# A change to a kernel

A Trainium2 kernel in raw Bass. Each change is traced through the code before it is run; then its result is given, and at the end why.

## The inputs

From the reference program:

~~~python
D_MODEL = 1024
BATCH = 1
SEQ = 256
DEPTH = 2
DA_HEADS = 4
DA_HEAD_DIM = 64
DA_WIDTH = DA_HEADS * 2 * DA_HEAD_DIM
CONV_CH = 512
CONV_WIDTH = 31
SB_HEADS = 8
SB_HEAD_DIM = 64
SB_WIDTH = SB_HEADS * SB_HEAD_DIM
N_BRANCH = 3
Q_BLOCK = 128
ROPE_THETA = 10000.0
MAX_POS_OFFSET = 1024
EPS = 1e-6
NEG_INF = -1e30
IN_SIZES = (DA_WIDTH, DA_WIDTH, DA_WIDTH, 2 * CONV_CH, SB_WIDTH, SB_WIDTH, SB_WIDTH, N_BRANCH * D_MODEL)
IN_COLS = sum(IN_SIZES)
IN_SPLITS = tuple(int(v) for v in np.cumsum(IN_SIZES)[:-1])
N_EXPERTS = 64
TOP_K = 8
N_GROUPS = 8
TOPK_GROUPS = 4
EXPERT_FF = 256
SHARED_FF = 256
ROUTED_SCALE = 2.5
EXPERT_BLOCK = 128
ROPE_THETA_2 = 500000.0
NEG = -1e30
GROUP_WIDTH = D_MODEL // 4
D_MIX = 4 * GROUP_WIDTH
MLA_HEADS = 4
MLA_NOPE = 64
MLA_ROPE = 32
MLA_QK = MLA_NOPE + MLA_ROPE
MLA_V = GROUP_WIDTH // MLA_HEADS
MLA_Q_RANK = 256
MLA_KV_RANK = 128
CONV_WIDTH_2 = 3
SG_CHUNK = 128
SG_GROUPS = 4
SG_GDIM = GROUP_WIDTH // SG_GROUPS
MOBA_HEADS = 4
def setup_inputs(seed=0):
    out = dict(first_inputs(seed))
    for name, value in second_inputs(seed + 1).items():
        if name != "x":
            out[name + "_2"] = value
    return out
def setup_inputs(seed=0):
    import zlib
    import numpy as np
    out = dict(_drawn_inputs(seed))
    spreads = {}
    factors = {'norm_mix_g': 3.433,
     'qn_g': 4.321,
     'kn_g': 6.071,
     'lam_q1': 3.756,
     'lam_k1': 5.643,
     'subln_g': 3.95,
     'b_dw': 4.658,
     'conv_ln_g': 5.285,
     'conv_ln_b': 8.0,
     'b_proj_b': 4.709,
     'mla_q_norm_g_2': 8.0,
     'mla_kv_norm_g_2': 8.0,
     'mla_q_g_2': 8.0,
     'mla_k_nope_g_2': 8.0,
     'mla_k_rope_g_2': 8.0,
     'sg_ln_g_2': 3.977,
     'sg_ln_b_2': 8.0,
     'moba_q_g_2': 8.0,
     'moba_k_g_2': 8.0}
    for name, (base, spread) in spreads.items():
        noise = np.random.default_rng([zlib.crc32(name.encode()), seed]).standard_normal(out[name].shape)
        drawn = base * np.exp(spread * noise) if base else spread * noise
        out[name] = __import__('jax').numpy.asarray(drawn.astype(out[name].dtype))
    for name, factor in factors.items():
        out[name] = (out[name] * factor).astype(out[name].dtype)
    return out
~~~

## The kernel

This version passes the check below. Parts that the changes do not touch are left out, as marked.

~~~python
from contextlib import ExitStack
import math
import numpy as np
import concourse.bass as bass
from concourse import mybir
F32 = mybir.dt.float32
I32 = mybir.dt.int32
BF16 = mybir.dt.bfloat16
F32R = mybir.dt.float32r
ALU = mybir.AluOpType
ACT = mybir.ActivationFunctionType
AX = mybir.AxisListType
P = 128
T = 2
SEQ = T * P
D = 1024
KT = D // P
DEPTH = 2
EPS = 1e-6
NEG = -1e30
CHUNK = 512
RING = 4
BANKS = 8
DA_HEADS, DA_HD = 4, 64
SB_HEADS, SB_HD = 8, 64
CONV_CH, TAPS = 512, 31
CT = CONV_CH // P
N_EXPERTS, N_GROUPS, TOPK_GROUPS, TOP_K, FF = 64, 8, 4, 8, 256
PER_GROUP = N_EXPERTS // N_GROUPS
ROUTED_SCALE = 2.5
UNROLL = 4
PAIRS = UNROLL // 2
SLOTS = 64
ROUNDS = SEQ // SLOTS - 1
EXTRA = SEQ * TOP_K // SLOTS
MAX_BLOCKS = N_EXPERTS + EXTRA
BLOCK_COLS = MAX_BLOCKS + 2 * UNROLL
PARTS = 3
# ... lines 39 to 47 left out
MLA_H, MLA_NOPE, MLA_ROPE, MLA_QK = 4, 64, 32, 96
MOBA_H, MOBA_HD, MOBA_ROT = 4, 64, 16
SG_G, GW = 4, 256
# ... lines 51 to 59 left out
    def __init__(self, sem, per_layer=1, credit=0):
        self.sem, self.n, self.credit = sem, per_layer, credit
    def at(self, layer, k=1):
# ... lines 63 to 90 left out
def bank_plan(names, psum, sems, before, use=Use):
# ... lines 92 to 102 left out
    full = [Signal(sems[0][b], fulls[b], before[0][b]) for b in range(BANKS)]
    free = [Signal(sems[1][b], frees[b], before[1][b]) for b in range(BANKS)]
    uses = {name: use(psum[b], full[b], free[b], kf, ke) for name, b, kf, ke in places}
    return uses, full, free
def broadcast(ap, axis, n):
    a = ap.unsqueeze(axis)
    shape = list(a.shape)
    shape[axis] = n
    return a.to_broadcast(shape)
def constants(nc, A, K, scratch, sem):
# ... lines 113 to 118 left out
    at = [0]
    def sb(*shape, dt=F32):
        n = int(np.prod(shape))
        piece = scratch[:, at[0]:at[0] + n]
        at[0] += n
        piece = piece if dt == F32 else piece.bitcast(dt)
        return piece.rearrange("p (a b) -> p a b", b=shape[1]) if len(shape) == 2 else piece
# ... lines 126 to 142 left out
    def pool_part(pool):
        nc.gpsimd.memset(K.pairs_before[:], 0)
        pool.drain().then_inc(from_pool, 1)
        for (first, count, _), theta, dim in zip(ROPES, (10000.0, 500000.0, 500000.0), (64, 32, 16)):
            for i in range(count):
                value = float(np.float32(theta) ** np.float32(-2.0 * i / dim))
                last = nc.gpsimd.memset(inv[:, first + i:first + i + 1], value)
        last.then_inc(from_pool, 1)
# ... lines 151 to 200 left out
        for first, count, which in ROPES:
# ... lines 202 to 255 left out
    if place in MOD_NEXT:
# ... lines 257 to 274 left out
        + [x for t in range(T) for x in branch_groups(2, 0, t)] + mod_groups("half", layer)
# ... lines 276 to 290 left out
def chunks_1(layer):
    first, following = layer == 0, layer + 1 < DEPTH
# ... lines 293 to 305 left out
def load_chunk_2(sp, A, K, l, name, s):
# ... lines 307 to 309 left out
    else:
        _, col, n, _ = next(c for c in CHUNKS_2 if c[0] == name)
        src = A["w_in_2"][l:l + 1, :, col:col + n].rearrange("a (p k) n -> p (a k) n", k=KT)
    for half in (slice(P // 2, P), slice(0, P // 2)) if name == "n0" else (slice(0, P),):
        sp.dma_start(K.slots[s][half, :, 0:n], src[half]).then_inc(K.slot_filled[s], 16)
def first_block(nc, A, K):
    ds = bass.ds
    with ExitStack() as ctx:
        def sb(name, shape, dt=F32):
            return ctx.enter_context(nc.sbuf_tensor(name, shape, dt))
        def sem(name):
            return ctx.enter_context(nc.semaphore(name))
# ... lines 322 to 334 left out
        mod_col = sb("mod_col", [P, 4, KT])
# ... lines 336 to 377 left out
        place_64 = sb("place_64", [P, T, 2, N_EXPERTS])
        place = sb("place", [P, T, 2, BLOCK_COLS])
# ... lines 380 to 386 stand in the diff
        extra_hot = sb("extra_hot", [P, ROUNDS, EXTRA])
        extra_any = sb("extra_any", [P, EXTRA])
# ... lines 389 to 391 left out
        sig_h = sb("sig_h", [P, T, FF])
        act_h = sb("act_h", [P, T, FF])
        act_t = sb("act_t", [P, T, 2, P])
        mod_buffers = [b[:].rearrange("p t n -> p (t n)") for b in (sig_h, act_h)] + [act_t[:].rearrange("p t f n -> p (t f n)")]
        mod_part = {c: mod_buffers[(c if c < MOD_FIRST else c - MOD_FIRST) % 3] for c in range(MOD_CHUNKS + MOD_FIRST)}
        z_flat = z[:].rearrange("p h n -> p (h n)")
        e1 = z_flat[:, 0:8 * SEQ].rearrange("p (h n) -> p h n", h=8)
        e0 = z_flat[:, 8 * SEQ:8 * SEQ + 8 * P].rearrange("p (h n) -> p h n", h=8)
# ... lines 400 to 402 left out
        yc_t = kc_t
        yb_t = conv
# ... lines 405 to 425 stand in the diff
        groups = [groups_1(layer) for layer in range(DEPTH)]
        uses_of, full, free = bank_plan([(layer, g) for layer in range(DEPTH) for g in groups[layer]], K.psum,
# ... lines 428 to 467 left out
        sh_h_done, sh_sig_ready, sh_act_ready, sh_turned, sh_act_t_ready, sh_done = (
            signal(f"shared_{n}", T) for n in ("h_done", "sigmoid_ready", "act_ready", "act_turned", "act_t_ready", "w2_done"))
        count_done, more_ready, index_done = signal("count_done"), signal("more_ready"), signal("index_done")
        extra_ready, place_t_ready, list_done = signal("extra_ready"), signal("place_t_ready"), signal("list_done")
# ... lines 472 to 480 stand in the diff
        y_bank = [[B[0]["=moe_y", t, h].tile for h in range(2)] for t in range(T)]
        h_bank, x_bank, o_bank, o_bank2 = (B[0][n].tile for n in ("-moe_h", "-moe_x", ("-moe_o", 0), ("-moe_o", 1)))
        o_banks = [o_bank, o_bank2]
        x_banks = [x_bank, o_bank]
        at_slot_weight = 3 * P
        sh_bank = [h_bank, x_bank]
        sh_turn_bank = [o_bank2, x_bank]
# ... lines 488 to 490 left out
        def blocks_before(eng, l):
            before = [eng.value_load(K.pairs_before[0:1, i, ds(l, 1)], min_val=0, max_val=DEPTH * MAX_BLOCKS // UNROLL)
                      for i in range(PAIRS)] if l > 0 else [0] * PAIRS
            def pairs(it, i):
                return before[0] + before[1] + it * PAIRS + (i + 1)
            def nth(it, j):
# ... lines 497 to 503 stand in the diff
            return last_turn, second, no_second
        const_sync, const_pool, const_vector, const_scalar, const_tensor = constants(nc, A, K, z_flat, sem)
        block = ctx.enter_context(nc.Block())
        @block.sync
        def _(sp):
            const_sync(sp)
            sp.sem_inc(h_done, PAIRS)
            sp.sem_inc(x_out.sem, T)
            def expert13(l, e, s):
                for i, name in enumerate(("w1", "w3")):
                    sp.dma_start(K.slots[s][:, 4 * i:4 * i + 4, :].rearrange("p k n -> p (k n)"),
                                 A[name][ds(l, 1), ds(e, 1)].rearrange("a b (p k) n -> p (a b k n)", k=KT))\
# ... lines 516 to 539 left out
            for l in range(DEPTH):
# ... lines 541 to 544 left out
                for name, s, before, reader in loads[l]:
                    if before is None and l > 0:
                        sp.wait_ge(h_done, pairs_before[0] + pairs_before[1] + PAIRS)
                    elif before is not None and before[0] == "mod_dve":
                        sp.wait_ge(dve_parts.sem, dve_parts.at(l, before[1] - DVE_CHUNKS[0] + 1))
                    elif before is not None:
                        sp.wait_ge(B[l][before].full, B[l][before].full_at(l))
# ... lines 552 to 556 left out
                    elif key in ("gt", "ug", "ua", "qa", "ka", "qc", "kc", "va", "vc"):
                        col = COLS_1[key] + (name[1] * D + name[2] * CHUNK if key == "gt" else 0)
# ... lines 559 to 592 left out
                for e in range(UNROLL):
                    before = loads[l][len(loads[l]) - RING + e][3]
                    if before is None:
                        sp.wait_ge(sh_h_done.sem, sh_h_done.at(l, T))
                    elif before[0] == "mod_dve":
                        sp.wait_ge(dve_parts.sem, dve_parts.at(l, before[1] - DVE_CHUNKS[0] + 1))
                    else:
                        sp.wait_ge(B[l][before].full, B[l][before].full_at(l))
# ... lines 601 to 607 left out
                if l + 1 < DEPTH:
                    sp.wait_ge(chosen_ready.sem, chosen_ready.at(l))
                    sp.sem_inc(wait_carrier, 1)
                    load_mod_params(ds(l + 1, 1))
                    load_conv_params(ds(l + 1, 1))
                    load_other_params(ds(l + 1, 1))
# ... lines 614 to 620 stand in the diff
                    sp.wait_ge(h_done, pairs(it, i))
                    sp.sem_inc(wait_carrier, 1)
                    for b, e in enumerate(experts):
                        expert13(l, e, 2 * i + b)
                    sp.wait_ge(o_done, nth(it, 2 * (i - PAIRS) + 1))
# ... lines 626 to 628 left out
                with sp.Fori(1, last_turn) as it:
                    for i in range(PAIRS):
# ... lines 631 to 636 left out
            for s in range(RING):
                sp.wait_ge(h_done, pairs_before[0] + pairs_before[1] + PAIRS)
# ... lines 639 to 661 left out
        def _(pe):
# ... lines 663 to 701 left out
            for l in range(DEPTH):
                def mod(place):
                    for what, c in mod_steps(place, l):
# ... lines 705 to 718 left out
                        else:
                            for half in range(2):
                                own = slice(64 * half, 64 * half + 64)
# ... lines 722 to 727 left out
                                mm = nc.tensor.matmul(bank[own, :], share, mod_part[c + half], start=True, stop=True,
                                                      skip_group_check=True)
# ... lines 730 to 751 left out
                    branch_gate(i, h, t)
                    branch_y(i, h, t)
                def by_rows(name):
# ... lines 755 to 761 stand in the diff
                    w = chunk(name, l)
                    for i in range(2):
                        columns((name, i), l, w, i, first)
                by_columns("ug", first=True)
# ... lines 766 to 768 left out
                nc.tensor.transpose(bank[:, 0:TAPS * CT], dw_rows[:], K.ident[0:TAPS * CT, 0:TAPS * CT])
                n_rows = 3 * CT + KT
                nc.tensor.transpose(bank[:, TAPS * CT:TAPS * CT + n_rows], ch_rows[:], K.ident[0:n_rows, 0:n_rows])\
# ... lines 772 to 805 left out
                for i in range(2):
                    bank = begin(("oc", i), l)
                    for j in range(2):
                        for par in range(2):
                            c = 2 * i + j
                            col = (2 * c + par) * SB_HD
# ... lines 812 to 818 left out
                for w in range(2):
                    for i in range(2):
                        bank = begin(("qkT", w, i), l)
                        for j in range(2):
                            for t in range(T):
                                col = w * 512 + (2 * i + j) * P
# ... lines 825 to 862 left out
                for t in range(T):
                    bank = begin(("oa", t), l)
                    for h in range(DA_HEADS):
                        col = slice(h * P, (h + 1) * P)
# ... lines 867 to 979 left out
                    nc.tensor.matmul(out, K.minus_slots[e64, :], extra_round[e64, :], start=False, stop=True)
                for t in range(T):
# ... lines 982 to 1013 stand in the diff
                        pe.wait_ge(w2_filled[2 * i + b], uses(it, i) * 16)
                    for h in range(2):
                        for f in range(2):
                            for b in range(2):
                                mm = nc.tensor.matmul(o_banks[h][b * SLOTS:(b + 1) * SLOTS, :],
                                                      turned[:, i, f, b * SLOTS:(b + 1) * SLOTS],
                                                      w2_slots[2 * i + b][:, f, h * CHUNK:(h + 1) * CHUNK],
                                                      start=(f == 0), stop=(f == 1), skip_group_check=True)
                        mm.then_inc(o_done, 1)
                def last_add():
                    pe.wait_ge(slot_of_ready, pairs(last_turn, second))
                    for t in range(T):
                        for h in range(2):
                            if t == 0:
                                pe.wait_ge(o_ready, nth(last_turn, 2 * second + h))
                            for c in range(HALVES):
                                mm = nc.tensor.matmul(y_bank[t][h][:], slot_of[:, PAIRS, t * P:(t + 1) * P],
                                                      o_parts[:, c, h * CHUNK:(h + 1) * CHUNK],
                                                      start=False, stop=True, skip_group_check=True)
                        mm.then_inc(y_done.sem, 1)
                def pair_add(it, i):
                    pe.wait_ge(slot_of_ready, pairs(it, i))
                    for h in range(2):
                        pe.wait_ge(o_ready, nth(it, 2 * i + h))
                        for t in range(T):
                            for c in range(HALVES):
                                nc.tensor.matmul(y_bank[t][h][:], slot_of[:, i % PAIRS, t * P:(t + 1) * P],
# ... lines 1041 to 1083 stand in the diff
        def _(act):
            def full_of(name, l):
                act.wait_ge(B[l][name].full, B[l][name].full_at(l))
# ... lines 1087 to 1110 left out
            def copy_out(name, l, dst, src, last=None, scale=1.0):
                nc.scalar.activation(dst, src, ACT.Copy, scale=scale).then_inc(B[l][name].free, 1)
            const_scalar(act)
            for l in range(DEPTH):
# ... lines 1115 to 1226 left out
                for t in range(T):
                    act.wait_ge(sh_h_done.sem, sh_h_done.at(l, t + 1))
                    nc.scalar.activation(sig_h[:, t, :], sh_bank[t][:, 0:FF], ACT.Sigmoid).then_inc(sh_sig_ready.sem, 1)
                for t in range(T):
                    act.wait_ge(sh_turned.sem, sh_turned.at(l, t + 1))
                    nc.scalar.activation(act_t[:, t], sh_turn_bank[t][:, 0:2 * P].rearrange("p (f n) -> p f n", f=2), ACT.Copy)\
                        .then_inc(sh_act_t_ready.sem, 1)
                act.wait_ge(index_done.sem, index_done.at(l))
                nc.scalar.activation(place_t, h_bank[:, 0:T * P].rearrange("p (t n) -> p t n", t=T), ACT.Copy)\
# ... lines 1236 to 1242 stand in the diff
                def copy_turned(it, i):
                    act.wait_ge(turn_done, pairs(it, i))
                    nc.scalar.activation(turned[:, i], o_bank2[:, 0:2 * P].rearrange("p (f n) -> p f n", f=2), ACT.Copy)\
                        .then_inc(turned_ready, 1)
                def o_split(it, i):
                    for h in range(2):
# ... lines 1249 to 1268 stand in the diff
            v = nc.vector
            def full_of(name, l):
                dve.wait_ge(B[l][name].full, B[l][name].full_at(l))
                return B[l][name].tile
            def norm_x(i, l):
                for t in range(T):
# ... lines 1275 to 1277 left out
                    v.tensor_scalar(K.xn[:, t, :], K.x[:, t, :], std[:, t:t + 1], None, ALU.mult)
# ... lines 1279 to 1292 left out
            for l in range(DEPTH):
# ... lines 1294 to 1308 left out
                def mod_columns(i):
                    pair = slice(2 * i, 2 * i + 2)
# ... lines 1311 to 1333 left out
                def merge(i, h, half):
# ... lines 1335 to 1344 left out
                    if i == 1:
                        for j in range(2):
                            own = slice(j * SEQ, (j + 1) * SEQ)
# ... lines 1348 to 1359 left out
                if l == 0:
                    mod(0, 2)
                if l == 0:
# ... lines 1363 to 1369 stand in the diff
                for i in range(2):
                    bank = full_of(("ua", i), l)
# ... lines 1372 to 1377 left out
                v.scalar_tensor_tensor(sp_[:].rearrange("p h n -> p (h n)"), z_flat, 0.0,
# ... lines 1379 to 1403 left out
                v.tensor_reduce(lam_s[:], lam_p[:], AX.X, ALU.add).then_inc(lam_s_ready.sem, 1)
# ... lines 1405 to 1483 left out
                v.tensor_reduce(oa_std[:], sq, AX.X, ALU.add).then_inc(oa_sq_ready.sem, 1)
# ... lines 1485 to 1497 left out
                v.tensor_tensor(conv[:], conv[:], broadcast(bank[:, 0:SEQ], 1, CT), ALU.subtract).then_inc(B[l]["cmean"].free, 1)
# ... lines 1499 to 1522 left out
                for t in range(T):
                    for h in range(2):
                        col = slice(h * CHUNK, (h + 1) * CHUNK)
                        bank = full_of(("wo", h, t), l)
                        v.tensor_tensor(y_tmp[:], bank[:], gate[:, 0, col], ALU.mult).then_inc(B[l]["wo", h, t].free, 1)
# ... lines 1528 to 1546 left out
                for t in range(T):
                    other, own = broadcast(g_score[:, t, :], 1, N_GROUPS), broadcast(g_score[:, t, :], 2, N_GROUPS)
# ... lines 1549 to 1631 left out
                v.tensor_tensor(K.pairs_before_f[:, 1, ds(l + 1, 1)], turns_f[:, 5:6], K.pairs_before_f[:, 1, one], ALU.add)
                dve.drain()
                v.tensor_copy(K.pairs_before[:], K.pairs_before_f[:])
                def split_weights(own):
                    slot_w = place[:, :, 1, own]
                    for c in range(PARTS):
                        v.tensor_copy(weight_parts[:, :, own, c], slot_w)
                        dve.drain()
# ... lines 1640 to 1686 stand in the diff
                    dve.drain().then_inc(slot_of_ready, 1)
                def o_split(it, i):
                    own = slot_weight[:, i % PAIRS:i % PAIRS + 1]
                    for h in range(2):
                        dve.wait_ge(o_done, nth(it, 2 * i + h))
                        v.scalar_tensor_tensor(o_gated[h], o_banks[h][:], own, gate[:, 1, h * CHUNK:(h + 1) * CHUNK], ALU.mult,
                                               ALU.mult).then_inc(o_gated_ready, 1)
                    for h in range(2):
                        col = slice(h * CHUNK, (h + 1) * CHUNK)
                        dve.wait_ge(o_first_ready, nth(it, 2 * i + h))
# ... lines 1697 to 1726 stand in the diff
                    mod_columns(0)
                for t in range(T):
                    dve.wait_ge(y_done.sem, y_done.at(l, t + 1))
                    for h in range(2):
                        col = slice(h * CHUNK, (h + 1) * CHUNK)
                        v.tensor_tensor(K.x[:, t, col], K.x[:, t, col], y_bank[t][h][:], ALU.add)\
# ... lines 1733 to 1748 left out
def second_block(nc, A, K, out, banks_before, slots_before):
    ds = bass.ds
    with ExitStack() as ctx:
        def sb(name, shape, dt=F32):
            return ctx.enter_context(nc.sbuf_tensor(name, shape, dt))
        def sem(name):
            return ctx.enter_context(nc.semaphore(name))
# ... lines 1756 to 1804 left out
        B, _, _ = bank_plan(GROUPS_2, K.psum, (K.bank_full, K.bank_free), banks_before)
# ... lines 1806 to 1810 left out
        for i, name in enumerate(names):
# ... lines 1812 to 1817 left out
            last = [readers[j] for j in range(s, len(names), RING) if readers[j]][-1]
# ... lines 1819 to 1842 left out
        def _(sp):
            sp.sem_inc(x_out.sem, T)
            sp.sem_inc(vn_ready.sem, 1)
            for l in range(DEPTH):
                for name, s, before, last in loads:
                    if before is None and l > 0:
                        sp.wait_ge(B[last].full, B[last].full_before(l))
                    elif before is not None:
                        sp.wait_ge(B[before].full, B[before].full_at(l))
# ... lines 1852 to 1877 left out
        def _(pe):
# ... lines 1879 to 1898 left out
            for l in range(DEPTH):
# ... lines 1900 to 1944 left out
                nc.tensor.transpose(bank[:, 6:6 + SG_G], sb_rows[:], K.ident[0:SG_G, 0:SG_G]).then_inc(B["vec"].full, 1)
# ... lines 1946 to 1994 left out
                for t in range(T):
                    bank = begin(("o", t), l)
                    for r in range(HEADS_2):
                        if r < MLA_H:
                            col, values = r * 64, lambda b, r=r: kv_nat[:, b, r, 64:128]
                        else:
                            head = 2 * ((r - MLA_H) % 2) + (r - MLA_H) // 2
                            col, values = (MLA_H + head) * 64, lambda b, head=head: seg("mv", GW)[:, b, head * 64:(head + 1) * 64]
# ... lines 2003 to 2018 left out
        def _(act):
# ... lines 2020 to 2022 left out
            def copy_out(name, l, dst, src):
                nc.scalar.activation(dst, src, ACT.Copy).then_inc(B[name].free, 1)
            def pairs(bank):
                return bank[:].rearrange("p (c n) -> p c n", c=2)
            for l in range(DEPTH):
# ... lines 2028 to 2042 left out
                def natural(name):
                    _, _, n, place = next(c for c in CHUNKS_2 if c[0] == name)
# ... lines 2045 to 2122 left out
        def _(dve):
# ... lines 2124 to 2153 left out
            for l in range(DEPTH):
# ... lines 2155 to 2243 left out
                for r0, groups in ((0, [("sm1", 0), ("sm1", 1)]), (MLA_H, [("sb1", 0), ("sb1", 1)])):
                    if r0:
                        src = full_of("sm0", l)[:].rearrange("p (h n) -> p h n", h=4)
                        v.tensor_tensor(e0[:, 0:4, :], src, broadcast(K.causal_neg[:], 1, 4), ALU.add).then_inc(B["sm0"].free, 1)
# ... lines 2248 to 2306 left out
                for t in range(T):
                    for h in range(2):
                        col = slice(h * CHUNK, (h + 1) * CHUNK)
                        bank = full_of(("wo", h, t), l)
                        v.tensor_tensor(K.x[:, t, col], K.x[:, t, col], bank[:], ALU.add).then_inc(B["wo", h, t].free, 1)
# ... lines 2312 to 2314 left out
def build(nc, A, out):
    with ExitStack() as ctx:
        K = Kept()
        def keep(name, shape, dt=F32):
            return ctx.enter_context(nc.sbuf_tensor(name, shape, dt))
        K.x = keep("x_tokens", [P, T, D])
        with nc.sbuf_tensor("xn", [P, T, D], F32) as K.xn:
            pass
        K.o_parts = keep("o_parts", [P, HALVES, D], F32R)
        K.h_t = keep("h_t", [P, KT, SEQ])
        ring = keep("weight_ring", [P, RING, KT, CHUNK])
        K.slots = [ring[:, s] for s in range(RING)]
        K.ident = keep("ident", [P, P])
        K.ident_half = keep("ident_half", [P, 64])
        K.token_row = keep("token_row", [P, SEQ], BF16)
        K.ones = keep("ones", [P, P])
        K.mean_conv = keep("mean_conv", [P, P])
        K.causal_neg = keep("causal_neg", [P, P])
        K.strict_neg = keep("strict_neg", [P, P])
        K.strict_01 = keep("strict_01", [P, P])
        K.tail = keep("tail", [P, P])
        K.head = keep("head", [P, P])
        K.lower8 = keep("lower8", [P, N_GROUPS, N_GROUPS])
        K.eps = keep("eps", [P, 1])
        K.lam_init = keep("lam_init", [P, DEPTH])
        K.lam_rest = keep("lam_rest", [P, DEPTH])
        K.sin = keep("sin", [P, T, N_FREQ])
        K.cos = keep("cos", [P, T, N_FREQ])
        K.c_act = keep("c_act", [P, KT])
        K.ramp = keep("ramp", [P, SLOTS + 1])
        K.part = keep("part", [P, 1])
        K.strict_twice = keep("strict_twice", [P, 2, N_EXPERTS])
        K.part_share = keep("part_share", [P, 1])
        K.minus_slots = keep("minus_slots", [P, P])
        K.full_rounds = keep("full_rounds", [P, ROUNDS])
        K.table = keep("block_table", [P, BLOCK_COLS], I32)
        K.turns = keep("turns", [P, 3, DEPTH], I32)
        K.pairs_before = keep("pairs_before", [P, PAIRS, DEPTH + 1], I32)
        K.pairs_before_f = keep("pairs_before_f", [P, PAIRS, DEPTH + 1])
        psum = ctx.enter_context(nc.psum_tensor("banks", [P, BANKS, 512], F32))
        K.psum = [psum[:, b] for b in range(BANKS)]
        K.bank_full, K.bank_free = ([ctx.enter_context(nc.semaphore(f"bank{b}_{what}")) for b in range(BANKS)]
                                    for what in ("full", "free"))
        K.slot_filled = [ctx.enter_context(nc.semaphore(f"slot{s}_filled")) for s in range(RING)]
# ... lines 2359 to 2380 left out
~~~

## The check

Each version is built for the chip and then run in the instruction-level simulator with its race detector on. The run must end, and the outputs must be finite and agree with the reference within bounds. A version can fail by a data race, a semaphore race, a deadlock, NaN or inf, wrong values, a read of memory that it has not written, or a refusal by the build. The simulator fills memory that was never written with NaN and refuses most reads of bytes that still belong to an earlier tile.

## Change 1, to the kernel above

~~~diff
--- before.py
+++ after.py
@@ -380,7 +380,7 @@
         weight_parts = sb("weight_parts", [P, T, BLOCK_COLS, PARTS], BF16)
         pair_weights = sb("pair_weights", [P, PAIRS, T, 2 * PARTS + 2], BF16)
         slot_token = sb("slot_token", [P, PAIRS])
-        slot_weight = sb("slot_weight", [P, PAIRS])
+        slot_weight = sb("slot_weight", [P, PAIRS + 1])
         more = sb("more", [P, ROUNDS + 1])
         more_below = sb("more_below", [P, ROUNDS + 1])
         extra_at = sb("extra_at", [P, ROUNDS + 1])
@@ -405,21 +405,24 @@
         merged_t = qk[:].rearrange("p t n -> p (t n)").rearrange("p (k n) -> p k n", k=KT)
         qk_rot = K.xn[:].rearrange("p t (h n) -> p t h n", n=DA_HD)
         qk_heads = qk[:].rearrange("p t (h n) -> p t h n", n=DA_HD)
-        cut, at = [], T * D
-        for n in (PAIRS * T * P // 2, FF, FF):
+        cut, at = [], PAIRS * KT * P + KT // 2 * P
+        for n in (PAIRS * T * P // 2, FF):
             cut.append(z_flat[:, at:at + n])
             at += n
         assert at <= SB_HEADS * (SEQ + P)
-        pick_hot = cut[0].bitcast(BF16).rearrange("p (i t s) -> p i t s", i=PAIRS, t=T)
-        sig_pair, act_pair = cut[1:3]
-        x_blk = K.h_t[:].rearrange("p k n -> p (k n)").rearrange("p (i k s) -> p i k s", i=PAIRS, k=KT)
+        turn_hot = cut[0].bitcast(BF16).rearrange("p (t s) -> p t s", t=T)
+        sig_pair = cut[1]
+        act_pair = sig_h[:, 0, :]
+        x_units = z_flat[:, 0:PAIRS * KT * P + KT // 2 * P].rearrange("p (u s) -> p u s", s=P)
+        x_blk = z_flat[:, 0:PAIRS * KT * P].rearrange("p (i k s) -> p i k s", i=PAIRS, k=KT)
+        x_held = x_units[:, PAIRS * KT:, :]
         place_t = ka_t[:].rearrange("p h n -> p (h n)")[:, 0:T * P].rearrange("p (t n) -> p t n", t=T)
         conv_flat = conv[:].rearrange("p c n -> p (c n)")
         turned = conv_flat[:, 0:PAIRS * 2 * P].rearrange("p (i f n) -> p i f n", i=PAIRS, f=2)
         o_parts = K.o_parts
         o_gated = [conv_flat[:, 512:1024], y_tmp[:]]
         w2_slots = [slots2[:, 0], slots2[:, 1], qk[:].rearrange("p t n -> p (t n)").rearrange("p (f n) -> p f n", f=2),
-                    z_flat[:, 0:T * D].rearrange("p (f n) -> p f n", f=2)]
+                    K.h_t[:].rearrange("p k n -> p (k n)").rearrange("p (f n) -> p f n", f=2)]
         xn_parts = sp_[:].rearrange("p h n -> p (h n)").bitcast(BF16).rearrange("p (t c k q) -> p t c k q", t=T, c=PARTS, k=KT)
         xn_rest = qk[:].rearrange("p t (k q) -> p t k q", k=KT)
         oa_heads = oa.rearrange("p t (h n) -> p (t h) n", n=2 * DA_HD)
@@ -472,9 +475,10 @@
         table_ready, parts_ready = signal("table_ready"), signal("xn_parts_ready")
         gather_done, x_ready, o_done, o_gated_ready, o_first_ready, o_ready = (
             sem(f"half_{n}") for n in ("gather_done", "x_ready", "o_done", "o_gated_ready", "o_first_ready", "o_ready"))
-        h_done, sig_ready_pair, act_ready, turn_done, turned_ready, hot_ready, weight_ready, slot_of_ready = (
-            sem(f"pair_{n}") for n in ("h_done", "sigmoid_ready", "act_ready", "turn_done", "turned_ready", "hot_ready",
-                                       "weight_ready", "slot_of_ready"))
+        h_done, sig_ready_pair, act_ready, turn_done, turned_ready, slot_of_ready = (
+            sem(f"pair_{n}") for n in ("h_done", "sigmoid_ready", "act_ready", "turn_done", "turned_ready", "slot_of_ready"))
+        hot_ready, slots_done, weight_ready, x_moved = (
+            sem(f"turn_{n}") for n in ("hot_ready", "slots_done", "weight_ready", "x_moved"))
         wait_carrier = sem("wait_carrier")
         moe_banks = [("=moe_y", t, h) for t in range(T) for h in range(2)] + ["-moe_h", "-moe_x", ("-moe_o", 0), ("-moe_o", 1)]
         assert all(groups[0].index(n) % BANKS == groups[layer].index(n) % BANKS for layer in range(DEPTH) for n in moe_banks)
@@ -497,7 +501,11 @@
                 return (before[0] + before[1] + it * PAIRS) * 2 + (j + 1)
             def uses(it, i):
                 return before[i] + it + 1
-            return nth, pairs, uses
+            def quarter(it, q):
+                return (before[0] + it) * 4 + (q + 1)
+            def moved(it):
+                return before[0] + it - l
+            return nth, pairs, uses, quarter, moved
         def turn_count(eng, l):
             last_turn = eng.value_load(K.turns[0:1, 0, ds(l, 1)], min_val=0, max_val=MAX_BLOCKS // UNROLL - 2) + 1
             second, no_second = (eng.value_load(K.turns[0:1, i, ds(l, 1)], min_val=0, max_val=1) for i in (1, 2))
@@ -614,7 +622,7 @@
                 sp.wait_ge(table_ready.sem, table_ready.at(l))
                 sp.sem_inc(wait_carrier, 1)
                 last_turn, second, no_second = turn_count(sp, l)
-                nth, pairs, uses = blocks_before(sp, l)
+                nth, pairs, uses, quarter, moved = blocks_before(sp, l)
                 def load_pair(it, i):
                     experts = [sp.value_load(K.table[0:1, ds(it * UNROLL + 2 * i + b, 1)], min_val=0, max_val=N_EXPERTS - 1)
                                for b in range(2)]
@@ -755,7 +763,7 @@
                     w = chunk(name, l)
                     for t in range(T):
                         rows((name, t), l, w, t, K.h_t)
-                nth, pairs, uses = blocks_before(pe, l)
+                nth, pairs, uses, quarter, moved = blocks_before(pe, l)
                 norm_turn(0, l)
                 mod("first")
                 def by_columns(name, first=False):
@@ -982,32 +990,40 @@
                     mm = nc.tensor.matmul(h_bank[:, at_weight + t * EXTRA:at_weight + (t + 1) * EXTRA],
                                           place_t[N_EXPERTS:P, t, :], extra_any[N_EXPERTS:P, :], start=True, stop=True)
                 mm.then_inc(list_done.sem, 1)
-                def gather(it, i, half):
-                    pe.wait_ge(hot_ready, pairs(it, i))
-                    for kk in range(KT // 2):
+                def gather(it, q):
+                    pe.wait_ge(hot_ready, uses(it, 0))
+                    for u in range(2):
                         for t in range(T):
                             for c in range(PARTS):
-                                mm = nc.tensor.matmul(x_banks[half][:, kk * P:(kk + 1) * P],
-                                                      xn_parts[:, t, c, half * KT // 2 + kk, :], pick_hot[:, i % PAIRS, t, :],
+                                mm = nc.tensor.matmul(x_banks[q % 2][:, u * PAIRS * P:(u + 1) * PAIRS * P],
+                                                      xn_parts[:, t, c, 2 * q + u, :], turn_hot[:, t, :],
                                                       start=(t == 0 and c == 0), stop=(t == T - 1 and c == PARTS - 1))
                     mm.then_inc(gather_done, 1)
+                def turn_slots():
+                    for i in range(PAIRS):
+                        for t in range(T):
+                            at_pair = at_slot_weight + i * 2 * (PARTS + 1)
+                            mm = nc.tensor.matmul(o_bank2[:, at_pair:at_pair + 2 * PARTS + 1], turn_hot[:, t, i * P:(i + 1) * P],
+                                                  pair_weights[:, i, t, 0:2 * PARTS + 1], start=(t == 0), stop=(t == T - 1),
+                                                  skip_group_check=True)
+                    mm.then_inc(slots_done, 1)
                 def pair_h(it, i):
                     for b in range(2):
                         pe.wait_ge(w13_filled[2 * i + b], uses(it, i) * 32)
                     for k in range(KT):
+                        if i == 0 and k in (4, 6):
+                            pe.wait_ge(x_ready, quarter(it, k // 2))
                         for b in range(2):
                             own = slice(b * SLOTS, (b + 1) * SLOTS)
                             mm = nc.tensor.matmul(h_bank[own, :], x_blk[:, i, k, own], w13(2 * i + b)[:, :, k, :],
                                                   start=(k == 0), stop=(k == KT - 1), skip_group_check=True)
                     mm.then_inc(h_done, 1)
-                def pair_turn(it, i):
+                def pair_turn(it, i, last=False):
                     pe.wait_ge(act_ready, pairs(it, i))
+                    if i > 0 and not last:
+                        turn_slots()
                     for f in range(2):
-                        nc.tensor.transpose(o_bank2[:, f * P:(f + 1) * P], act_pair[:, f::2], K.ident[:])
-                    for t in range(T):
-                        mm = nc.tensor.matmul(o_bank2[:, at_slot_weight:at_slot_weight + 2 * PARTS + 1], pick_hot[:, i, t, :],
-                                              pair_weights[:, i, t, 0:2 * PARTS + 1], start=(t == 0), stop=(t == T - 1),
-                                              skip_group_check=True)
+                        mm = nc.tensor.transpose(o_bank2[:, f * P:(f + 1) * P], act_pair[:, f::2], K.ident[:])
                     mm.then_inc(turn_done, 1)
                 def pair_w2(it, i):
                     for b in range(2):
@@ -1041,43 +1057,51 @@
                                                  o_parts[:, c, h * CHUNK:(h + 1) * CHUNK],
                                                  start=False, stop=True, skip_group_check=True)
                 def pair(it, i, first=False, last=False):
-                    pe.wait_ge(x_ready, nth(it, 2 * i + 1))
+                    if i == 0:
+                        pe.wait_ge(x_ready, quarter(it, 1))
+                    elif not first:
+                        pe.wait_ge(x_moved, moved(it))
                     pair_h(it, i)
                     if not last:
-                        gather(it, i + 1, 0)
-                    if not first:
+                        if i > 0:
+                            pe.wait_ge(x_ready, quarter(it + 1, 0))
+                        gather(it + 1, 2 * i)
+                    if i > 0 or not first:
                         pe.wait_ge(o_ready, nth(it, 2 * i - 1))
                     if not last:
-                        gather(it, i + 1, 1)
-                    pair_turn(it, i)
-                    if first:
+                        gather(it + 1, 2 * i + 1)
+                    pair_turn(it, i, last)
+                    if first and i == 0:
                         turns.extend(turn_count(pe, l))
                     else:
                         pair_add(it, i - 1)
                     pe.wait_ge(turned_ready, pairs(it, i))
-                    pe.wait_ge(weight_ready, pairs(it, i))
                     if not last:
-                        pe.wait_ge(x_ready, nth(it, 2 * i + 3))
+                        pe.wait_ge(x_ready, quarter(it + 1, 2 * i + 1))
+                        if i > 0:
+                            pe.wait_ge(weight_ready, uses(it + 1, 0))
                     pair_w2(it, i)
                 pe.wait_ge(parts_ready.sem, parts_ready.at(l))
                 pe.wait_ge(sh_act_t_ready.sem, sh_act_t_ready.at(l, T))
-                gather(0, 0, 0)
+                gather(0, 0)
                 shared_w2(1, slots2[:, 1], (0,))
                 pe.wait_ge(table_ready.sem, table_ready.at(l))
-                gather(0, 0, 1)
+                gather(0, 1)
                 shared_w2(1, slots2[:, 1], (1,))
+                turn_slots()
+                for q in (2, 3):
+                    pe.wait_ge(x_ready, quarter(0, q - 2))
+                    gather(0, q)
+                pe.wait_ge(weight_ready, uses(0, 0))
                 turns = []
                 for i in range(PAIRS):
-                    pair(0, i, first=(i == 0))
+                    pair(0, i, first=True)
                 last_turn, second, no_second = turns
                 with pe.Fori(1, last_turn) as it:
                     for i in range(PAIRS):
                         pair(it, i)
                 pair(last_turn, 0, last=True)
                 with pe.If(no_second < 1):
-                    pe.wait_ge(o_ready, nth(last_turn, 1))
-                    for half in range(2):
-                        gather(last_turn, 1, half)
                     pair(last_turn, 1, last=True)
                 last_add()
         @block.scalar
@@ -1236,7 +1260,7 @@
                     .then_inc(place_t_ready.sem, 1)
                 act.wait_ge(table_ready.sem, table_ready.at(l))
                 last_turn, second, no_second = turn_count(act, l)
-                nth, pairs, uses = blocks_before(act, l)
+                nth, pairs, uses, quarter, moved = blocks_before(act, l)
                 def sigmoid(it, i):
                     act.wait_ge(h_done, pairs(it, i) + PAIRS)
                     nc.scalar.activation(sig_pair, h_bank[:, 0:FF], ACT.Sigmoid).then_inc(sig_ready_pair, 1)
@@ -1249,20 +1273,25 @@
                         col = slice(h * CHUNK, (h + 1) * CHUNK)
                         act.wait_ge(o_gated_ready, nth(it, 2 * i + h))
                         nc.scalar.activation(o_parts[:, 0, col], o_gated[h], ACT.Copy).then_inc(o_first_ready, 1)
-                def pair(it, i, first=False):
+                def move_held(it):
+                    act.wait_ge(x_ready, quarter(it, 1))
+                    nc.scalar.activation(x_blk[:, 1, 0:KT // 2, :], x_held, ACT.Copy).then_inc(x_moved, 1)
+                def pair(it, i, first=False, last=False):
                     if not first:
                         o_split(it, i - 1)
                     sigmoid(it, i)
+                    if i > 0 and not last:
+                        move_held(it + 1)
                     copy_turned(it, i)
                 for i in range(PAIRS):
                     pair(0, i, first=(i == 0))
                 with act.Fori(1, last_turn) as it:
                     for i in range(PAIRS):
                         pair(it, i)
-                pair(last_turn, 0)
+                pair(last_turn, 0, last=True)
                 o_split(last_turn, 0)
                 with act.If(no_second < 1):
-                    pair(last_turn, 1, first=True)
+                    pair(last_turn, 1, first=True, last=True)
                     o_split(last_turn, 1)
         @block.vector
         def _(dve):
@@ -1363,7 +1392,7 @@
                     dve.wait_ge(mod_params.sem, mod_params.at(l, mod_params.n))
                     mod_columns(0)
                 modulate(0, l)
-                nth, pairs, uses = blocks_before(dve, l)
+                nth, pairs, uses, quarter, moved = blocks_before(dve, l)
                 mod_on_dve(4)
                 mod_on_dve(5)
                 dve.wait_ge(ug_ready.sem, ug_ready.at(l, 2))
@@ -1640,47 +1669,54 @@
                         if c < PARTS - 1:
                             v.tensor_tensor(slot_w, slot_w, weight_parts[:, :, own, c], ALU.subtract)
                             dve.drain()
-                def one_hot(it, i):
-                    col = ds(it * UNROLL + 2 * i, 2)
-                    v.tensor_tensor(pick_hot[:, i % PAIRS].rearrange("p t (b s) -> p t b s", b=2), broadcast(place[:, :, 0, col], 3, SLOTS),
-                                    broadcast(broadcast(K.ramp[:, 1:1 + SLOTS], 1, 2), 1, T), ALU.is_equal)
-                    v.tensor_copy(pair_weights[:, i % PAIRS, :, 0:2 * PARTS].rearrange("p t (b c) -> p t b c", b=2),
-                                  weight_parts[:, :, col, :])
+                def one_hot(it):
+                    col = ds(it * UNROLL, UNROLL)
+                    v.tensor_tensor(turn_hot.rearrange("p t (b s) -> p t b s", b=UNROLL), broadcast(place[:, :, 0, col], 3, SLOTS),
+                                    broadcast(broadcast(K.ramp[:, 1:1 + SLOTS], 1, UNROLL), 1, T), ALU.is_equal)
+                    for i in range(PAIRS):
+                        own = ds(it * UNROLL + 2 * i, 2)
+                        v.tensor_copy(pair_weights[:, i, :, 0:2 * PARTS].rearrange("p t (b c) -> p t b c", b=2),
+                                      weight_parts[:, :, own, :])
                     dve.drain().then_inc(hot_ready, 1)
                 split_weights(slice(0, N_EXPERTS))
                 if l == 0:
                     for t in range(T):
                         v.tensor_scalar(pair_weights[:, :, t, 2 * PARTS:2 * PARTS + 1], broadcast(K.part[:], 1, PAIRS),
                                         1.0 + t * P, None, ALU.add)
-                one_hot(0, 0)
+                one_hot(0)
                 dve.wait_ge(list_done.sem, list_done.at(l))
                 v.tensor_copy(K.table[:, N_EXPERTS:MAX_BLOCKS], o_bank[:, at_expert:at_expert + EXTRA])
                 for i, (bank, c) in enumerate(((o_bank, at_place), (h_bank, at_weight))):
                     v.tensor_copy(place[:, :, i, N_EXPERTS:MAX_BLOCKS], bank[:, c:c + T * EXTRA].rearrange("p (t b) -> p t b", t=T))
                 dve.drain().then_inc(table_ready.sem, 1)
                 split_weights(slice(N_EXPERTS, MAX_BLOCKS))
-                def block_x(it, i, half):
-                    dve.wait_ge(gather_done, nth(it, 2 * i + half))
-                    ks = slice(half * KT // 2, (half + 1) * KT // 2)
-                    x = x_blk[:, i % PAIRS, ks, :]
-                    v.tensor_tensor(x, x_banks[half][:].rearrange("p (k s) -> p k s", k=KT // 2), broadcast(mod_col[:, 3, ks], 2, P), ALU.mult)
-                    dve.drain()
-                    v.tensor_tensor(x, x, broadcast(mod_col[:, 2, ks], 2, P), ALU.add).then_inc(x_ready, 1)
+                def block_x(it, q, held=False):
+                    dve.wait_ge(gather_done, quarter(it, q))
+                    for u in range(2):
+                        k = 2 * q + u
+                        out = x_units[:, k:k + 2 * KT + 1:2 * KT, :] if held else x_units[:, k:k + KT + 1:KT, :]
+                        last = v.tensor_scalar(out, x_banks[q % 2][:, u * PAIRS * P:(u + 1) * PAIRS * P].rearrange(
+                            "p (i s) -> p i s", i=PAIRS), mod_col[:, 3, k:k + 1], mod_col[:, 2, k:k + 1], ALU.mult, ALU.add)
+                    last.then_inc(x_ready, 1)
                 def pair_act(it, i):
                     dve.wait_ge(sig_ready_pair, pairs(it, i))
                     v.tensor_tensor(act_pair, h_bank[:, 0:FF], sig_pair, ALU.mult)
                     dve.drain()
                     v.tensor_tensor(act_pair, act_pair, h_bank[:, FF:2 * FF], ALU.mult).then_inc(act_ready, 1)
-                def slot_weights(it, i, last=False):
-                    dve.wait_ge(turned_ready, pairs(it, i))
-                    v.tensor_copy(slot_token[:, i:i + 1], o_bank2[:, at_slot_weight + 2 * PARTS:at_slot_weight + 2 * PARTS + 1])
-                    for b in range(2):
-                        own = slice(b * SLOTS, (b + 1) * SLOTS)
-                        weights = v.tensor_reduce(slot_weight[own, i:i + 1],
-                                                  o_bank2[own, at_slot_weight + b * PARTS:at_slot_weight + (b + 1) * PARTS],
-                                                  AX.X, ALU.add)
-                    weights.then_inc(weight_ready, 1)
-                    dve.drain()
+                def slot_weights(it, first=False):
+                    if not first:
+                        dve.wait_ge(turned_ready, pairs(it - 1, 1))
+                    dve.wait_ge(slots_done, uses(it, 0))
+                    for i in range(PAIRS):
+                        at_pair = at_slot_weight + i * 2 * (PARTS + 1)
+                        to = i if first else 2 * i
+                        v.tensor_copy(slot_token[:, i:i + 1], o_bank2[:, at_pair + 2 * PARTS:at_pair + 2 * PARTS + 1])
+                        for b in range(2):
+                            own = slice(b * SLOTS, (b + 1) * SLOTS)
+                            weights = v.tensor_reduce(slot_weight[own, to:to + 1],
+                                                      o_bank2[own, at_pair + b * PARTS:at_pair + (b + 1) * PARTS], AX.X, ALU.add)
+                    dve.drain().then_inc(weight_ready, 1)
+                def slot_rows(it, i, last=False):
                     if last:
                         v.tensor_scalar(slot_of[:, PAIRS], K.token_row[:], slot_token[:, i:i + 1], None, ALU.is_equal)
                     v.tensor_scalar(slot_of[:, i], K.token_row[:], slot_token[:, i:i + 1], None, ALU.is_equal)
@@ -1697,30 +1733,37 @@
                         v.tensor_tensor(o_parts[:, 1, col], o_gated[h], o_parts[:, 0, col].bitcast(F32), ALU.subtract)\
                             .then_inc(o_ready, 1)
                 def pair(it, i, first=False, last=False):
+                    if i == 0 and not last:
+                        one_hot(it + 1)
+                    if i > 0 or not first:
+                        o_split(it, i - 1)
+                    if i == 0 and not first:
+                        v.tensor_copy(slot_weight[:, 1:2], slot_weight[:, 2:3])
+                    pair_act(it, i)
+                    slot_rows(it, i, last)
                     if not last:
-                        one_hot(it, i + 1)
-                    if not first:
-                        o_split(it, i - 1)
-                    pair_act(it, i)
-                    if not last:
-                        for half in range(2):
-                            block_x(it, i + 1, half)
-                    slot_weights(it, i, last)
-                for half in range(2):
-                    block_x(0, 0, half)
+                        if i == 0 and not first:
+                            dve.wait_ge(x_moved, moved(it))
+                        for q in (2 * i, 2 * i + 1):
+                            block_x(it + 1, q, held=(i == 0))
+                        if i > 0:
+                            slot_weights(it + 1)
+                block_x(0, 0)
+                block_x(0, 1)
+                slot_weights(0, first=True)
+                block_x(0, 2)
+                block_x(0, 3)
                 last_turn, second, no_second = turn_count(dve, l)
                 for i in range(PAIRS):
-                    pair(0, i, first=(i == 0))
+                    pair(0, i, first=True)
                 with dve.Fori(1, last_turn) as it:
                     for i in range(PAIRS):
                         pair(it, i)
                 pair(last_turn, 0, last=True)
                 o_split(last_turn, 0)
                 with dve.If(no_second < 1):
-                    one_hot(last_turn, 1)
-                    for half in range(2):
-                        block_x(last_turn, 1, half)
-                    pair(last_turn, 1, first=True, last=True)
+                    pair_act(last_turn, 1)
+                    slot_rows(last_turn, 1, last=True)
                     o_split(last_turn, 1)
                 if l + 1 < DEPTH:
                     dve.wait_ge(mod_params.sem, mod_params.at(l + 1, mod_params.n))
~~~

### Trace

1. Hunks in diff order.
   - `slot_weight` gains a third column.
   - The `z_flat` carve changes. `x_blk` moves from `K.h_t` to `z_flat`, `x_held` is new, `turn_hot` replaces `pick_hot`, `act_pair` moves into `sig_h[:, 0, :]`, and w2 slot 3 moves from `z_flat` to `K.h_t`.
   - Semaphores: `hot_ready` and `weight_ready` become per turn; `slots_done` and `x_moved` are new.
   - `quarter` and `moved` are new counters.
   - PE: `gather` per quarter, `turn_slots`, waits inside `pair_h`, a new `pair`, and an If with fewer waits.
   - ACT: `move_held`.
   - DVE: `one_hot` per turn, `block_x` per quarter, `slot_weights` split from `slot_rows`, and a column copy 2 to 1.

2. Space in `z_flat`: it holds 8*(256+128) = 3072 floats. `x_units` takes 2*8*128 + 4*128 = 2560, `turn_hot` 256 (512 bf16 = 2x256), and `sig_pair` 256. The end is 3072, so the assert holds with equality.

3. Unit indices. Not held: `x_units[:, k:k+KT+1:KT]` gives units k and k+8, which are pair 0 and pair 1. Held: `k:k+2*KT+1:2*KT` gives k and k+16, so k=3 gives 3 and 19, the last of 20. `block_x(it+1, q, held=(i == 0))` holds only q=0,1, so held units 16..19 match `x_held`. Each output is [P,2,128], equal to the 256 PSUM columns. Both pointer scalars are `mod_col` columns of one dtype, and only one tensor comes from PSUM.

4. Counts. A layer has last_turn+1 turns, and `uses(it, 0)` already counts these with before[0]. Gathers: four for turn 0, then four per turn for it+1 = 1..last_turn. `quarter(it,q) = (before[0]+it)*4+q+1` agrees. `hot_ready`, `slots_done` and `weight_ready` rise once per turn. `move_held` runs for turns 1..last_turn, one fewer per layer, which is the `- l` in `moved`. For l=1 with 20 turns before, x_moved starts at 19 and `moved(1)` = 20. It agrees.

5. First turn on PE. `gather(0,0)` fills x_bank after `sh_act_t_ready`, `gather(0,1)` fills o_bank after `table_ready`, and `turn_slots` writes o_bank2 columns 384..398. Quarters 2 and 3 wait for x_ready 1 and 2. DVE runs block_x 0, 1, slot_weights, block_x 2, 3. PE issues the slots before gather 2, so no cycle forms. PE then waits `weight_ready` before any transpose into o_bank2.

6. Middle trip, banks, pair (it,0). x_bank was last read for quarter(it,2), and PE waited quarter 2 and 3 at k=4 and k=6 before `gather(it+1, 0)`. o_bank holds w2 results of the previous pair; `o_ready` nth(it,-1) precedes `gather(it+1, 1)`. Before `pair_w2` PE waits quarter(it+1,1), so DVE has read o_bank.

7. Pair (it,1). quarter(it+1,0) frees x_bank, and o_ready nth(it,1) frees o_bank and o_bank2. `turn_slots` then writes o_bank2 beside the transposes. Could DVE read o_bank2 while PE or ACT uses it? `slot_weights` waits `turned_ready` and `slots_done`; PE's remaining work before `weight_ready` is in other banks. That bank is closed by `pe.wait_ge(weight_ready, uses(it + 1, 0))`. A later `start` clears bits but not finished data, so both slot groups survive.

8. Is `x_blk` overwritten too early? Pair 0 units 0..3 are written in DVE pair(it,0) after `pair_act(it,0)`, whose `sig_ready_pair` follows h_done(it,0). Units 4..7 and 12..15 follow `pair_act(it,1)` in the same way. ACT writes pair 1 units 8..11 after `sigmoid(it,1)`. The Trainium skill's TensorE page says matmuls complete in program order, so h_done covers all reads.

9. Is `x_held` reused too early? DVE waits `moved(it)` before writing turn it+1, and PE waits `moved(it)` before pair_h(it,1). At it=0 nothing was held, and `elif not first` skips the wait. ACT moves after quarter(it+1,1), produced by DVE in pair(it,0), so it does not depend on that ACT pair's `copy_turned`. There is no cycle.

10. `turn_hot` and `pair_weights`: `one_hot(it+1)` opens DVE pair(it,0). By then DVE has waited gather_done quarter(it,3) and slots_done for turn it, so every reader has finished. It also builds columns for a missing second pair. The largest column is 23*4+3 = 95, below MAX_BLOCKS 96, and all 96 are written in `place` and `weight_parts`.

11. `slot_weight`: turn it+1 writes columns 0 and 2 after o_split(it,0) has used column 0. Column 1 stays for o_split(it,1), read in pair(it+1,0) as `-1 % 2` = 1, and only then does column 2 overwrite it. The drain in `pair_act` stands between that copy and column 1's next reader. The first turn writes 0 and 1 and skips the copy; the last turn copies.

12. `slot_token` is rewritten after `slot_rows(it,1)`. Moving `slot_rows` off `turned_ready` raises the question of slot_of. `slot_of[0]` was last read by pair_add(it-1,0) in PE pair(it-1,1), before pair_h(it,0). `slot_of[1]` was read in pair(it,0), before pair_h(it,1). Since `pair_act` follows h_done, both are safe.

13. Tail. The If no longer gathers: turn last_turn was wholly gathered in pair(last-1), and its x_moved increment is outside the If. PE still waits o_ready nth(last,1) inside `pair`. ACT issues sigmoid, turn copy and split, and DVE issues act, rows and split, for the second pair. A skipped second pair leaves no unmatched wait.

14. `act_pair` in `sig_h`: its MoE-time writer is DVE, and `act_ready` of the previous pair precedes the next h. The shared sigmoid wrote it earlier, with its consumers before sh_act_t_ready. The alias `mod_part` is not written in the printed turn loop, and the next layer follows `y_done`.

15. w2 slot 3 in `K.h_t`: 8*256 = 2048 floats, viewed as 2x1024. Could a first DMA land while h_t is still read? The printed ring loads wait `sh_h_done`, `h_done`, `dve_parts` or earlier bank signals and `load_pair` follows `table_ready`, but the first-turn w2 loads lie in lines left out. This cannot be closed fully. After the MoE, h_t is rewritten only after x depends on y_done, behind all w2 matmuls.

16. Two semaphores are added net; the total is not visible.

17. Weighing: no printed line breaks an order, a count or a shape. The riskiest new access is the held half of x, closed by `pe.wait_ge(x_moved, moved(it))` and `dve.wait_ge(x_moved, moved(it))`. What remains is the unseen first w2 load into h_t, which would show as a data race. The forecast is a pass.

Verdict before the run: it passes the check (chance of passing: 75 in 100).

### Result

The version passed the check. It also gave the right result on a Trainium2 chip.

## Why change 1 passed

A near version failed with a data race:

~~~text
RaceCondition: Single-core race (core 0)
WRITE(o_parts) without proper synchronization with prior op WRITE(xn) that updates w2_slot3_filled to 16, but this WRITE only waited on w2_slot3_filled >= 0. The prior op is SDMA packets on HWDGE queue of SP (qSPDynamicHW) engines 0,1,2,3,4,5,6,7,8,9,10,11,12,13,14,15 (#77 on engine 0).
Prior Instruction I-172 :  SP DMACopy out=[dt.float32@xn_set:[[2048, 128], [1, 2048]]] in=[dt.float32@in_w2_set+786432:[[2048, 128], [1, 2048]]] queue=qSPDynamicHW mode=Copy oob_is_err=True cce_op=AluOpType.bypass single_packet=False ant_dge_precooked=True  update:S[w2_slot3_filled]+=16
[cut]
~~~

From that version to this one:

~~~diff
--- before.py
+++ after.py
@@ -413,5 +413,5 @@
         turn_hot = cut[0].bitcast(BF16).rearrange("p (t s) -> p t s", t=T)
         sig_pair = cut[1]
-        act_pair = K.h_t[:].rearrange("p k n -> p (k n)")[:, 0:FF]
+        act_pair = sig_h[:, 0, :]
         x_units = z_flat[:, 0:PAIRS * KT * P + KT // 2 * P].rearrange("p (u s) -> p u s", s=P)
         x_blk = z_flat[:, 0:PAIRS * KT * P].rearrange("p (i k s) -> p i k s", i=PAIRS, k=KT)
@@ -423,5 +423,5 @@
         o_gated = [conv_flat[:, 512:1024], y_tmp[:]]
         w2_slots = [slots2[:, 0], slots2[:, 1], qk[:].rearrange("p t n -> p (t n)").rearrange("p (f n) -> p f n", f=2),
-                    K.xn[:]]
+                    K.h_t[:].rearrange("p k n -> p (k n)").rearrange("p (f n) -> p f n", f=2)]
         xn_parts = sp_[:].rearrange("p h n -> p (h n)").bitcast(BF16).rearrange("p (t c k q) -> p t c k q", t=T, c=PARTS, k=KT)
         xn_rest = qk[:].rearrange("p t (k q) -> p t k q", k=KT)
@@ -1019,6 +1019,8 @@
                                                   start=(k == 0), stop=(k == KT - 1), skip_group_check=True)
                     mm.then_inc(h_done, 1)
-                def pair_turn(it, i):
+                def pair_turn(it, i, last=False):
                     pe.wait_ge(act_ready, pairs(it, i))
+                    if i > 0 and not last:
+                        turn_slots()
                     for f in range(2):
                         mm = nc.tensor.transpose(o_bank2[:, f * P:(f + 1) * P], act_pair[:, f::2], K.ident[:])
@@ -1069,7 +1071,5 @@
                     if not last:
                         gather(it + 1, 2 * i + 1)
-                    pair_turn(it, i)
-                    if i > 0 and not last:
-                        turn_slots()
+                    pair_turn(it, i, last)
                     if first and i == 0:
                         turns.extend(turn_count(pe, l))
~~~

The place where it could most easily have broken is the home of w2 slot 3. `x_blk` now takes the `z_flat` bytes that this slot had before, so the slot needs 2 × 1024 floats per partition elsewhere. This version gives it `K.h_t[:]`, which is made by `keep` and no longer holds `x_blk`.

The near version put the slot in `K.xn[:]`. In `build`, `with nc.sbuf_tensor("xn", [P, T, D], F32) as K.xn:` closes at once, and `K.o_parts = keep(...)` is the next allocation, so it takes those bytes. The message names that pair: I-172, an SP DMA that writes 2048 floats on each of 128 partitions of `xn`, against a write to `o_parts` that waited only on `w2_slot3_filled >= 0`.

The write instruction is cut off, but the printed writers of `o_parts` in the turns are ACT and DVE in `o_split`. Those wait on `o_gated_ready`, `o_done` and `o_first_ready`. For pair 0 none of these says that the same turn's load of slot 3 has landed, since `pair_w2` waits `w2_filled[2 * i + b]` only for the two slots of its own pair. The skill's DMA page states the rule: a DMA's data has landed only at its full completion count.

With the slot in `K.h_t`, `act_pair` cannot stay there, since its first FF floats would lie under the weights. `act_pair = sig_h[:, 0, :]` takes it out. The diff also moves `turn_slots()` ahead of the transposes; the message says nothing about that move.

The trace in hindsight. The forecast was right. Step 15 came nearest to the risk: it picked out slot 3 in `K.h_t` as an access that could not be closed fully, and step 17 named the fault it would show as a data race. Its first-turn load rests on left-out lines; the result settles in the simulator, and the right values on the chip agree, that this load is ordered behind the readers of `h_t`. Step 14 also rests partly on left-out writers of `mod_part`. Step 16's unseen semaphore total is settled by the build. What the trace did not reach is that `xn` and `o_parts` share bytes, which is why the slot could not go to `xn`.

To carry over. When a change moves a DMA-filled buffer onto another tensor's bytes, check at the allocation whether that tensor's scope has already closed and what is allocated next, then list every writer of those bytes and the wait that orders it with the load.
